# A change to a kernel

A Trainium2 kernel in raw Bass. Each change is traced through the code before it is run; then its result is given, and at the end why.

## The inputs

From the reference program:

~~~python
D_MODEL = 1024
BATCH = 1
SEQ = 512
DEPTH = 1
CHUNK = 64
D_MIX = D_MODEL
RET_WIDTH = D_MIX // 2
RET_HEADS = 4
RET_HEAD_DIM = RET_WIDTH // RET_HEADS
POOL_WIDTH = D_MIX - RET_WIDTH
POOL_WINDOWS = (2, 4, 8, 16)
POOL_GROUPS = len(POOL_WINDOWS)
POOL_GROUP_WIDTH = POOL_WIDTH // POOL_GROUPS
D_IN = 4 * RET_WIDTH + POOL_WIDTH
ROPE_BASE = 10000.0
N_EXPERTS = 32
TOP_K = 4
D_FF_EXPERT = D_MODEL
SWIGLU_LIMIT = 7.0
SWIGLU_ALPHA = 1.702
MOE_BLOCK = 128
EPS = 1e-6
kernel_name = "hybrid_retention_pool_moe_block"
_drawn_inputs = setup_inputs
def setup_inputs(seed: int = 0) -> dict:
    key = jax.random.key(seed)
    ks = jax.random.split(key, 16)
    f32 = jnp.float32
    L, E, D, F = DEPTH, N_EXPERTS, D_MODEL, D_FF_EXPERT
    return {
        "x": jax.random.normal(ks[0], (BATCH, SEQ, D), f32),
        "norm_mix_w": 1.0 + 0.02 * jax.random.normal(ks[1], (L, D), f32),
        "w_in": jax.random.normal(ks[2], (L, D, D_IN), f32) * D ** -0.5,
        "ret_norm_w": 1.0 + 0.02 * jax.random.normal(ks[3], (L, RET_WIDTH), f32),
        "w_pool": jax.random.normal(ks[4], (L, POOL_GROUPS, POOL_GROUP_WIDTH, POOL_GROUP_WIDTH), f32) * POOL_GROUP_WIDTH ** -0.5,
        "pool_scale": 1.0 + 0.02 * jax.random.normal(ks[5], (L, POOL_WIDTH), f32),
        "w_out": jax.random.normal(ks[6], (L, D_MIX, D), f32) * D_MIX ** -0.5,
        "norm_ffn_w": 1.0 + 0.02 * jax.random.normal(ks[7], (L, D), f32),
        "w_router": jax.random.normal(ks[8], (L, D, E), f32) * D ** -0.5,
        "b_router": 0.01 * jax.random.normal(ks[9], (L, E), f32),
        "w_gu": jax.random.normal(ks[10], (L, E, D, 2 * F), f32) * D ** -0.5,
        "b_gu": 0.02 * jax.random.normal(ks[11], (L, E, 2 * F), f32),
        "w_down": jax.random.normal(ks[12], (L, E, F, D), f32) * F ** -0.5,
        "b_down": 0.02 * jax.random.normal(ks[13], (L, E, D), f32),
        "norm_final_w": 1.0 + 0.02 * jax.random.normal(ks[14], (D,), f32),
    }
def setup_inputs(seed=0):
    import zlib
    import numpy as np
    out = dict(_drawn_inputs(seed))
    spreads = {}
    factors = {'ret_norm_w': 3.325, 'b_gu': 6.197, 'b_down': 7.044, 'norm_final_w': 2.87}
    for name, (base, spread) in spreads.items():
        noise = np.random.default_rng([zlib.crc32(name.encode()), seed]).standard_normal(out[name].shape)
        drawn = base * np.exp(spread * noise) if base else spread * noise
        out[name] = __import__('jax').numpy.asarray(drawn.astype(out[name].dtype))
    for name, factor in factors.items():
        out[name] = (out[name] * factor).astype(out[name].dtype)
    return out
~~~

## The kernel

This version passes the check below. Parts that the changes do not touch are left out, as marked.

~~~python
from contextlib import ExitStack
import concourse.bass as bass
from concourse import mybir
ALU = mybir.AluOpType
ACT = mybir.ActivationFunctionType
AX_X = mybir.AxisListType.X
F32 = mybir.dt.float32
BF16 = mybir.dt.bfloat16
F16 = mybir.dt.float16
I32 = mybir.dt.int32
U32 = mybir.dt.uint32
P = 128
CAP = 88
# ... lines 14 to 20 left out
SCALE_W = 32.0
SCALE_A = 64.0
SCALE_G = 1024.0
UNSCALE = 1.0 / (SCALE_X * SCALE_W)
def build_program(nc, x, norm_mix_w, w_in, ret_norm_w, w_pool, pool_scale, w_out, norm_ffn_w, w_router,
                  b_router, w_gu, b_gu, w_down, b_down, norm_final_w, rope, decay, small, zeros, out):
    _, S, D = x.shape
    E = w_router.shape[2]
    F = w_down.shape[2]
    NT = S // P
    KD = D // P
    W = w_in.shape[2] // 5
    H = W // P
    NF = 2 * F // P
    BLOCKS = -(-S // CAP)
    RANKS = BLOCKS * CAP
# ... lines 37 to 44 left out
    GB = 4
    PER = NF // GB
    assert D == F and W == 512 and H == 4 and NT == 4 and GU_CH == 8 and S == 512 and PER * CAP <= 512 and CAP <= P - E
    x_kept = nc.dram_tensor("x_kept", [S, D], F32, kind="Internal").ap()
    planes = nc.dram_tensor("planes", [ROWS_K, D], F32, kind="Internal").ap()
    nothing = nc.dram_tensor("nothing", [1, P], F32, kind="Internal").ap()
    with ExitStack() as ctx:
        def sb(name, shape, dt=F32):
            return ctx.enter_context(nc.sbuf_tensor(name, shape, dt))
        def sem(name):
            return ctx.enter_context(nc.semaphore(name))
        ring = sb("ring", [P, CH, SLOT])
        arena = sb("arena", [P, 24160])
# ... lines 58 to 63 left out
        reg_vg = region(2048 + 2048 + 2560)
# ... lines 65 to 86 left out
        parts = reg_vg[:, 0:4096].bitcast(F16).rearrange("p (i t d) -> p i t d", i=2, t=NT)
        nf_row = reg_vg[:, 4096:5120]
        h2T = reg_d.rearrange("p (b k c) -> p b k c", b=2, k=KD)
# ... lines 90 to 95 stand in the diff
        onehot = reg_p[:, 2048:2048 + NT * CAP // 2].bitcast(F16).rearrange("p (t c) -> p t c", t=NT)
        is_kth = reg_p[:, 2304:2816].rearrange("p (t k e) -> p t k e", t=NT, k=TOP_K)
        of_kth = reg_p[:, 2816:3328].rearrange("p (t k e) -> p t k e", t=NT, k=TOP_K)
        BD = P - E
        y_last = reg_p[:, 3328:4352]
        wg = reg_p[:, 4352:4352 + NT * P].rearrange("p (t c) -> p t c", t=NT)
# ... lines 102 to 107 stand in the diff
        iota32 = sm[:, 256:288]
        token = sm[:, 288:288 + NT]
        no_row = sm[:, 298:299]
        corr = sm[:, 320:384].rearrange("p (g c) -> p g c", g=H)
        ranks = sm[:, 384:384 + RANKS]
# ... lines 113 to 140 left out
        rank1 = sb("rank1", [P, E, NT])
# ... lines 142 to 150 left out
        ps = ctx.enter_context(nc.psum_tensor("ps", [P, 8, 512], F32))
# ... lines 152 to 243 left out
        routed = sem("routed")
# ... lines 245 to 249 left out
        act32_ready = sem("act32_ready")
        ah_ready = sem("ah_ready")
        chunk_used = sem("chunk_used")
# ... lines 253 to 259 left out
        act_ready = sem("act_ready")
        row_ready = sem("row_ready")
        meta_made = sem("meta_made")
        meta_done = sem("meta_done")
        meta_ready = sem("meta_ready")
# ... lines 265 to 271 stand in the diff
                                              "glu", "lin", "prod", "sig", "act32", "ah", "act",
                                              "row", "stored", "meta_done", "meta", "pad")}
        more_loaded = [sem(f"more_loaded{s}") for s in range(RAW)]
        passed = sem("passed")
        tail_loaded = sem("tail_loaded")
        wg_turned = sem("wg_turned")
        wgT_ready = sem("wgT_ready")
# ... lines 279 to 302 left out
        total = reg_vg[:, 0:4096].rearrange("p (t d) -> p t d", t=NT)
        def pair(i):
            return raw(raw_slot(E // 2, 0, DN_CH + i)).rearrange("p (k d) -> p k d", k=2)
        def qk_tile(i, n):
            return (qT if n < 4 else kT)[:, i, :, (n % 4) * P:(n % 4 + 1) * P]
        def phase(c):
            return (c - DN_CH) % RAW
# ... lines 310 to 323 left out
        def nth(s, c):
            return CH * s + c - DN_CH
# ... lines 326 to 341 left out
        ROWS = ps[0:CAP, 4:6, :]
# ... lines 343 to 364 left out
        def pe_bias(pe, e):
            for b in range(GB):
                for j in range(PER):
                    pe.matmul(GU[:, b, j * CAP:(j + 1) * CAP], bgu_parts[:, gu_cols(b, j)],
                              own[:, bass.ds(e, 1)].to_broadcast([P, CAP]), start=(j == 0), stop=False,
                              skip_group_check=True)
        def pe_gu(pe, slot, q, k, b):
            for j in range(PER):
# ... lines 373 to 384 stand in the diff
            return dve.tensor_tensor(
                onehot, ranks[:, bass.ds(first_rank, CAP)].unsqueeze(1).to_broadcast([P, NT, CAP]),
                rank1[:, bass.ds(e, 1), :].rearrange("p a t -> p (a t)").unsqueeze(2).to_broadcast([P, NT, CAP]),
                ALU.is_equal)
        def act_xT(act, q, i):
            src = (MISC if i == 0 else YT)[:, :, 0:4 * CAP]
            return act.activation(xT[:, q, i].rearrange("p (a k) c -> p a (k c)", a=2), src, ACT.Copy)
# ... lines 392 to 403 left out
        def dve_glu(dve):
            return dve.tensor_scalar(gub[:, :, 0], GU[:, :, 0:2 * CAP], LIM, UNSCALE, ALU.min, ALU.mult)
        def dve_lin(dve):
            return dve.tensor_scalar(gub[:, :, 1], GU[:, :, 2 * CAP:4 * CAP], LIM, -LIM, ALU.min, ALU.max)
        def dve_prod(dve):
# ... lines 409 to 419 stand in the diff
            return act.activation(rows[0:CAP, half * 512:(half + 1) * 512], ROWS[:, half, :], ACT.Copy, scale=scale)
        def most_slots(eng):
            eng.wait_ge(counts_ready, 1)
            return eng.value_load(count_max_i[0:1, 0:1], min_val=0, max_val=S)
        def ending(eng, most, rest, block, skip_block, setup=None):
            with eng.If(most <= CAP):
                rest()
            with eng.Else():
                if setup:
                    setup()
                with eng.Fori(0, E) as e:
                    c = eng.value_load(count_i[0:1, bass.ds(e, 1)], min_val=0, max_val=S)
                    with eng.Fori(1, BLOCKS) as b:
                        with eng.If(c > b * CAP):
                            block(e, b, e * (BLOCKS - 1) + b)
                            eng.sem_inc(passed, 1)
# ... lines 436 to 444 left out
        def _(sp):
# ... lines 446 to 457 left out
            for c in range(1, 5):
# ... lines 459 to 465 left out
                if c == 1:
                    sp.dma_start(reg_r[:, 0:1024], rope).then_inc(rope_loaded, 16)
                    sp.dma_start(reg_d, decay).then_inc(dec_loaded, 16)
                    sp.dma_start(rw_sb, ret_norm_w[0:1, :].to_broadcast([P, W])).then_inc(rw_loaded, 16)
                    sp.dma_start(wp_sb, w_pool[0].rearrange("g c d -> c g d")).then_inc(wpool_loaded, 16)
                    sp.dma_start(wr_sb[:, :, :], w_router[0].rearrange("(k p) e -> p k e", p=P)).then_inc(router_loaded, 16)
                    sp.dma_start(br_sb[:, :], b_router[0:1, :].to_broadcast([P, E])).then_inc(router_loaded, 16)
# ... lines 473 to 477 left out
            def chunk(h, q, c):
                s = 2 * h + q
                slot = raw_slot(h, q, c)
# ... lines 481 to 484 left out
                else:
                    sp.wait_ge(low_ready, nth(s, c) - SLOTS + 1)
                ins = load_gu(sp, c, s, slot) if c < GU_CH else load_dn(sp, c - GU_CH, s - 1, slot)
                ins.then_inc(slot_loaded[slot], 16)
# ... lines 489 to 499 left out
            for k in range(TOP_K):
                sp.dma_start(planes[k * S:(k + 1) * S, :], zeros).then_inc(zeroed, 16)
# ... lines 502 to 510 left out
            def keep(i):
                for t in (2 * i, 2 * i + 1):
                    sp.wait_ge(x2_ready, t + 1)
                    sp.dma_start(x_kept[t * P:(t + 1) * P, :], x_sb[:, t, :]).then_inc(kept_stored[i], 16)
# ... lines 515 to 530 left out
            for j in range(DN_CH):
                slot = raw_slot(E // 2, 0, j)
                sp.wait_ge(low_ready, nth(E, j) - SLOTS + 1)
                load_dn(sp, j, E - 1, slot).then_inc(slot_loaded[slot], 16)
# ... lines 535 to 543 left out
                sp.wait_ge(more["stored"], 16 * n)
            def skip(n):
                for s in range(RAW):
# ... lines 547 to 557 stand in the diff
                for t in range(NT):
                    sp.wait_ge(out_ready, t + 1)
                    sp.dma_start(out_d[:, t, :], total[:, t, :]).then_inc(out_stored, 16)
# ... lines 561 to 563 left out
        def _(pool):
# ... lines 565 to 567 left out
            pool.tensor_tensor(win_half(win_split(1)[:, 1], 1), win_half(win(1), 1), win_half(win_split(1)[:, 0], 1),
                               ALU.subtract).then_inc(win_pool_low, 1)
            pool.wait_ge(rw_loaded, 16)
            for t in range(NT):
                pool.wait_ge(silu_ready, t + 1)
                pool.tensor_tensor(gate_sb[:, t, :], gate_sb[:, t, :], rw_sb, ALU.mult).then_inc(gate_ready, 1)
            step = 0
            pool.wait_ge(pad_ready, 1)
            for n, g in enumerate(reversed(range(H))):
# ... lines 577 to 581 left out
                while w < WINDOWS[g]:
# ... lines 583 to 587 left out
                    pool.wait_ge(pool_step, step)
# ... lines 589 to 594 left out
            pool.tensor_copy(slot_row[64:SCAT, :], no_row[64:SCAT, :].to_broadcast([SCAT - 64, E]))\
                .then_inc(spare_placed, 1)
            pool.tensor_copy(more_row[64:SCAT, :], no_row[64:SCAT, :]).then_inc(spare_placed, 1)
            pool.wait_ge(zeroed, 16 * TOP_K)
            def add_rows(e):
                if e:
# ... lines 601 to 611 stand in the diff
                pool.wait_ge(zeroed, 16 * TOP_K)
                pool.wait_ge(more["pad"], n)
# ... lines 614 to 616 left out
            def skip(n):
                pool.sem_inc(more["pad"], 1)
# ... lines 619 to 625 stand in the diff
            act.dma_start(nm_row, norm_mix_w[0:1, :].to_broadcast([P, D])).then_inc(nm_loaded, 16)
            act.dma_start(sm[:, :], small).then_inc(small_loaded, 16)
# ... lines 628 to 651 left out
            def high_win(c):
# ... lines 653 to 658 left out
                for half in (0, 1):
# ... lines 660 to 666 left out
                    act.activation(win_half(win_split(c)[:, 0], half), win_half(win(c), half), ACT.Copy,
                                   scale=SCALE_W).then_inc(win_high, 1)
            def high_win0(half):
                act.wait_ge(win_loaded[0] if half else win0_loaded, 16)
                act.activation(win_half(win_split(0)[:, 0], half), win_half(win(0), half), ACT.Copy,
                               scale=SCALE_W).then_inc(win_high, 1)
# ... lines 673 to 702 left out
            def high_wout(half, piece):
# ... lines 704 to 708 left out
                act.activation(wout_piece(wout_split(half)[:, 0], piece), wout_piece(wout(half), piece), ACT.Copy,
                               scale=SCALE_W).then_inc(wout_high, 1)
# ... lines 711 to 716 left out
            for h in range(H):
# ... lines 718 to 723 left out
                if h == H - 1:
                    act.dma_start(nf_row, norm_ffn_w[0:1, :].to_broadcast([P, D])).then_inc(nf_loaded, 16)
# ... lines 726 to 729 left out
            for h in range(H):
                act.wait_ge(mix_turned, h + 1)
                act.wait_ge(z_done, 20)
                act.activation(mixT[:, 0, h, :], bank(("mix", h)), ACT.Copy, scale=SCALE_X).then_inc(mix_high, 1)
# ... lines 734 to 746 left out
            def high_part(t):
                act.wait_ge(xn2_ready, t + 1)
                act.activation(parts[:, 0, t, :], xn2[:, t % 2], ACT.Copy, scale=SCALE_X).then_inc(hi_ready, 1)
# ... lines 750 to 757 left out
            def high(h, q, c):
                r = raw_slot(h, q, c)
                act.wait_ge(slot_loaded[r], loaded(h, q, c))
                act.wait_ge(chunk_used, nth(2 * h + q, c) - RAW + 1)
                act_high(act, phase(c), r).then_inc(high_ready, 1)
# ... lines 763 to 768 left out
            for t in range(NT):
# ... lines 770 to 772 left out
                if t == 1:
                    act.wait_ge(bgu_loaded, 32)
                    act.activation(bgu_parts[0:64, :], bgu_raw, ACT.Copy, scale=SCALE_W).then_inc(bgu_high, 1)
# ... lines 776 to 784 left out
            def slots(e):
                act.wait_ge(meta_done, e + 1)
                if isinstance(e, int) and e == 0:
                    act.wait_ge(spare_placed, 2)
# ... lines 789 to 793 left out
            act.dma_start(fin_w, norm_final_w.rearrange("(a d) -> a d", a=1).to_broadcast([P, D])).then_inc(tail_loaded, 16)
            act.dma_start(y_last[BD:P, :], b_down[0]).then_inc(tail_loaded, 16)
            def finish_rows(e, done, first=False):
                act.wait_ge(chunk_used, done)
                act.wait_ge(meta_ready, e + 1)
                if first:
                    act.wait_ge(pad_cleared, 2)
                else:
                    act.wait_ge(scattered, 16 * e)
                for half in range(2):
                    act_row(act, half, y_row, slot_gate[0:CAP, bass.ds(e, 1)]).then_inc(row_ready, 1)
            def sigmoid(e):
                act.wait_ge(glu_ready, e + 1)
# ... lines 807 to 813 stand in the diff
                columns(s, q, 0)
                if not last:
                    slots(s)
                high(h, q, 1)
                sigmoid(s - 1)
                high(h, q, 2)
                high(h, q, 3)
                finish_rows(s - 2, nth(s, 0), first)
                high(h, q, 4)
# ... lines 823 to 850 left out
            high(0, 1, 10)
            high(0, 1, 11)
# ... lines 853 to 856 left out
                stage(h, 1)
            stage(E // 2 - 1, 0)
# ... lines 859 to 871 stand in the diff
                act_row(act, half, y_last, 1.0 / (SCALE_A * SCALE_W)).then_inc(row_ready, 1)
# ... lines 873 to 879 stand in the diff
                    if c >= RAW:
                        act.wait_ge(more["used"], CH * (n - 1) + c - RAW + 1)
                    act_high(act, c % RAW, c % RAW).then_inc(more["high"], 1)
                for i in (1, 0):
                    act.wait_ge(more["gathered"], 2 * n - i)
                    act_xT(act, 0, i).then_inc(more["xT"], 1)
# ... lines 886 to 892 left out
                act_ah(act).then_inc(more["ah"], 1)
# ... lines 894 to 901 left out
            def skip(n):
                act.sem_inc(more["high"], CH)
                for k in ("meta", "sig", "ah"):
                    act.sem_inc(more[k], 1)
                act.sem_inc(more["row"], 1)
                act.sem_inc(more["xT"], 2)
# ... lines 908 to 916 left out
        def _(pe):
# ... lines 918 to 933 left out
            def half_k(n, c, ks):
                for k in ks:
                    for step, (i, j) in enumerate(((0, 0), (0, 1), (1, 0))):
                        if c < 4:
                            lhsT, rhs = hT[:, i, k, (n % 4) * P:(n % 4 + 1) * P], win_split(c)[:, j, k * W:(k + 1) * W]
                        else:
                            col = k * W + (H - 1 - (n - 16)) * P
# ... lines 941 to 1027 left out
            def project(m):
                t, half = m // 2, m % 2
                take(pe, ("out", m))
                for n in range(KD):
# ... lines 1032 to 1035 left out
                    col = (k % H) * D + half * 512
# ... lines 1037 to 1093 left out
            def gate_up(s, q, k, c):
                pe.wait_ge(low_ready, nth(s, c) + 1)
                for b in range(GB):
                    mm = pe_gu(pe, phase(c), q, k, b)
                mm.then_inc(chunk_used, 1)
# ... lines 1099 to 1105 stand in the diff
                pe_bias(pe, s)
                pe.wait_ge(xT_ready, 2 * s + 2)
                for k in range(4):
                    gate_up(s, q, k, k)
                if not last:
                    pe.wait_ge(meta_ready, s + 1)
                gate_up(s, q, 4, 4)
                pe.wait_ge(row_ready, 2 * s - 2)
# ... lines 1114 to 1122 left out
                pe.wait_ge(act_ready, s)
# ... lines 1124 to 1130 left out
            pe.wait_ge(routed, 1)
# ... lines 1132 to 1150 left out
            pe.wait_ge(act_ready, 1)
# ... lines 1152 to 1155 left out
            for h in range(2, E // 2 - 1):
                stage(2 * h, 0)
# ... lines 1158 to 1167 stand in the diff
            pe.wait_ge(act_ready, E)
# ... lines 1169 to 1176 stand in the diff
                pe_meta(pe, e).then_inc(more["meta_done"], 1)
                for i in (1, 0):
                    pe_gather(pe, i).then_inc(more["gathered"], 1)
                pe_bias(pe, e)
                pe.wait_ge(more["xT"], 2 * n)
                for k in range(KD):
                    pe.wait_ge(more["low"], CH * (n - 1) + k + 1)
                    for i in range(GB):
# ... lines 1185 to 1187 left out
                for j in range(DN_CH):
                    pe.wait_ge(more["low"], CH * (n - 1) + GU_CH + j + 1)
                    for f in (2 * j, 2 * j + 1):
                        mm = pe_down(pe, (GU_CH + j) % RAW, f)
                    mm.then_inc(more["used"], 1)
                pe.wait_ge(more["stored"], 16 * n)
            def skip(n):
                pe.sem_inc(more["gathered"], 2)
# ... lines 1196 to 1214 stand in the diff
            steps = [0]
            def step(ins):
                ins.then_inc(dve_step, 1)
                steps[0] += 1
                dve.wait_ge(dve_step, steps[0])
# ... lines 1220 to 1232 left out
            def low_h(t):
                for i in range(2):
                    dve.wait_ge(h_high, 2 * t + i + 1)
                    ins = dve.scalar_tensor_tensor(
# ... lines 1237 to 1241 left out
                    dve.sem_inc(hT_ready, 1)
            def low_win(c, half):
                dve.wait_ge(win_high, 2 * c + half + 1)
                dve.scalar_tensor_tensor(win_half(win_split(c)[:, 1], half), win_half(win(c), half), SCALE_W,
                                         win_half(win_split(c)[:, 0], half), ALU.mult, ALU.subtract).then_inc(win_low, 1)
            def first_norm(t):
# ... lines 1248 to 1250 left out
                dve.scalar_tensor_tensor(xn1[:, t % 2], x_sb[:, t, :], rstd[:, t, 0:1], nm_row,
                                         ALU.mult, ALU.mult).then_inc(xn_ready, 1)
# ... lines 1253 to 1263 left out
            def rotate(n):
# ... lines 1265 to 1276 left out
                ins = dve.tensor_tensor(tmp[:, :, 64:128], zz[:, :, 0:64], sb_[:, :, 64:128], ALU.mult)
                free(ins, ("z", n))
                emptied(dve, ("z", n))
                dve.tensor_tensor(dst, dst, tmp, ALU.add).then_inc(rot_ready, 1)
            def silu(t):
                dve.wait_ge(sig_gate, t + 1)
                ins = dve.scalar_tensor_tensor(gate_sb[:, t, :], bank(("z", 8 + t)), UNSCALE, gate_sb[:, t, :],
# ... lines 1284 to 1286 left out
                dve.sem_inc(silu_ready, 1)
            def decayed(h):
# ... lines 1289 to 1291 left out
                for i in range(NT):
                    n = S - i * P
                    dve.wait_ge(scores_done, NT * h + i + 1)
                    ins = dve.tensor_tensor(sT[:, h % 2, off:off + n], bank(("s", h, i))[:, 0:n], dec[:, h, 0:n], ALU.mult)
# ... lines 1296 to 1298 left out
                dve.sem_inc(sT_ready, NT)
            def head_norm(h):
                inverse_root(4 + h, NT, P)
                dve.wait_ge(gate_ready, NT)
                for j in range(NT):
                    ins = dve.scalar_tensor_tensor(
# ... lines 1305 to 1308 left out
                dve.sem_inc(mixtok_ready, 1)
# ... lines 1310 to 1314 left out
            def qk_low(n):
                dve.wait_ge(qk_high, n + 1)
                ins = dve.scalar_tensor_tensor(qk_tile(1, n), bank(("qk", n)).rearrange("p (h c) -> p h c", h=H), SCALE_X,
# ... lines 1318 to 1320 left out
            dve.tensor_scalar(ps_w[:, :], ps_w[:, :], SCALE_X, None, ALU.mult).then_inc(scale_made, 1)
# ... lines 1322 to 1345 left out
            def pooled(n):
# ... lines 1347 to 1349 left out
                dve.scalar_tensor_tensor(pT[:, g, PADS:PADS + S], s[:, PADS:PADS + S], 1.0 / WINDOWS[g],
                                         pT[:, g, PADS:PADS + S], ALU.mult, ALU.subtract).then_inc(pooled_ready, 1)
# ... lines 1352 to 1376 left out
            def residual(t):
                for half in range(2):
# ... lines 1379 to 1381 left out
                    ins = dve.scalar_tensor_tensor(xs, bank(("out", m)), UNSCALE, xs, ALU.mult, ALU.add)
# ... lines 1383 to 1385 left out
                dve.sem_inc(x2_ready, 1)
            def normed(t):
# ... lines 1388 to 1390 left out
                dve.scalar_tensor_tensor(xn2[:, t % 2], x_sb[:, t, :], rstd[:, 8 + t, 0:1], nf_row,
                                         ALU.mult, ALU.mult).then_inc(xn2_ready, 1)
            def low_part(t):
                dve.wait_ge(hi_ready, t + 1)
                dve.scalar_tensor_tensor(parts[:, 1, t, :], xn2[:, t % 2], SCALE_X, parts[:, 0, t, :],
                                         ALU.mult, ALU.subtract).then_inc(parts_ready, 1)
                dve.wait_ge(parts_ready, t + 1)
            def low(h, q, c):
                dve.wait_ge(high_ready, nth(2 * h + q, c) + 1)
                dve_low(dve, phase(c), raw_slot(h, q, c)).then_inc(low_ready, 1)
            def choose(t):
# ... lines 1402 to 1404 left out
                ins = dve.tensor_tensor(logit[:, t, :], bank(("log", t, 0))[:, 0:E], br_sb[:, :], ALU.add)
# ... lines 1406 to 1414 left out
                dve.tensor_scalar(negmax[:, t:t + 1], top8[:, t, 0:1], -1.0, None, ALU.mult).then_inc(top_ready, 1)
            for n in range(4):
                low(0, 0, DN_CH + n)
            for t in range(NT):
                if t == NT - 1:
                    dve.memset(late[64:P, :], 0.0)
                    dve.wait_ge(bgu_high, 1)
                    dve.scalar_tensor_tensor(bgu_parts[32:64, :], bgu_raw[32:64, :], SCALE_W, bgu_parts[32:64, :],
                                             ALU.mult, ALU.subtract).then_inc(bgu_ready, 1)
                residual(t)
                if t == 0:
                    dve.memset(y_last[64:BD, :], 0.0).then_inc(pad_cleared, 1)
# ... lines 1427 to 1444 left out
            dve.sem_inc(counts_ready, 1)
            low(0, 0, DN_CH + 4)
            low(0, 0, DN_CH + 5)
            def gates_and_meta():
# ... lines 1449 to 1453 left out
                step(dve.tensor_tensor(of_kth, is_kth, gates[:, :, :].unsqueeze(3).to_broadcast(every), ALU.mult))
                step(dve.tensor_reduce(gdense, of_kth.rearrange("p t k e -> p t e k"), AX_X, ALU.add))
                step(dve.tensor_scalar(meta[:, :, :, 0], gdense.rearrange("p t e -> p e t"), SCALE_G, None, ALU.mult))
                step(dve.scalar_tensor_tensor(meta[:, :, :, 1], gdense.rearrange("p t e -> p e t"), SCALE_G,
                                              meta[:, :, :, 0], ALU.mult, ALU.subtract))
                kth = of_kth[:, :, 0, :]
                step(dve.scalar_tensor_tensor(kth, is_kth[:, :, 2, :], 2.0, is_kth[:, :, 1, :], ALU.mult, ALU.add))
                step(dve.scalar_tensor_tensor(kth, is_kth[:, :, 3, :], 3.0, kth, ALU.mult, ALU.add))
# ... lines 1462 to 1473 stand in the diff
                    dve.wait_ge(act_ready, e)
                dve_glu(dve).then_inc(glu_ready, 1)
                dve_lin(dve).then_inc(gu_taken, 1)
            def multiplied(e):
                dve.wait_ge(glu_ready, e + 1)
                dve.wait_ge(gu_taken, e + 1)
                dve_prod(dve).then_inc(prod_ready, 1)
            def activated(e):
                dve.wait_ge(prod_ready, e + 1)
                dve.wait_ge(sig_ready, e + 1)
# ... lines 1484 to 1490 stand in the diff
            def stage(h, q, last=False):
                s = 2 * h + q
                low(h, q, 0)
                multiplied(s - 1)
                low(h, q, 1)
                low(h, q, 2)
                activated(s - 1)
                low(h, q, 3)
                if not last:
# ... lines 1500 to 1502 left out
                act_low_part(s - 1)
                for c in range(6, 10):
                    low(h, q, c)
# ... lines 1506 to 1511 stand in the diff
                    taken(s, nth(s, GU_CH))
                    low(h, q, 11)
            gates_and_meta()
# ... lines 1515 to 1521 stand in the diff
            taken(0, GU_CH, first=True)
            low(0, 1, 3)
            low(0, 1, 4)
            multiplied(0)
            low(0, 1, 5)
            activated(0)
# ... lines 1528 to 1534 left out
            taken(1, nth(1, GU_CH))
            low(0, 1, 11)
            stage(1, 0)
            stage(1, 1)
            with dve.Fori(2, E // 2 - 1) as h:
                stage(h, 0)
# ... lines 1541 to 1550 stand in the diff
            def one(e, b, n):
                dve_onehot(dve, e, b * CAP).then_inc(more["onehot"], 1)
                for c in range(GU_CH):
                    dve.wait_ge(more["high"], CH * (n - 1) + c + 1)
# ... lines 1555 to 1565 left out
                dve_al(dve).then_inc(more["act"], 1)
                for c in range(GU_CH, CH):
                    dve.wait_ge(more["high"], CH * (n - 1) + c + 1)
                    dve_low(dve, c % RAW, c % RAW).then_inc(more["low"], 1)
                dve.wait_ge(more["stored"], 16 * n)
            def skip(n):
                dve.sem_inc(more["low"], CH)
                for k in ("onehot", "glu", "lin", "prod", "act32", "act"):
                    dve.sem_inc(more[k], 1)
            def last_activated():
                dve.wait_ge(act_ready, E)
            most = most_slots(dve)
            done = steps[0]
            def rest():
# ... lines 1580 to 1589 stand in the diff
                        xs = total[:, t, half * 512:(half + 1) * 512]
                        dve.tensor_tensor(xs, ps[:, 2 * t + half, :], xs, ALU.add).then_inc(acc_ready, 1)
                def finish(t):
# ... lines 1593 to 1606 stand in the diff
def shape_constants(seq):
    import numpy as np
    half = P // 2
# ... lines 1610 to 1657 left out
~~~

## The check

Each version is built for the chip and then run in the instruction-level simulator with its race detector on. The run must end, and the outputs must be finite and agree with the reference within bounds. A version can fail by a data race, a semaphore race, a deadlock, NaN or inf, wrong values, a read of memory that it has not written, or a refusal by the build. The simulator fills memory that was never written with NaN and refuses most reads of bytes that still belong to an earlier tile.

## Change 1, to the kernel above

~~~diff
--- before.py
+++ after.py
@@ -90,6 +90,7 @@
         xn2 = reg_r.rearrange("p (b c) -> p b c", b=2)
         xT = reg_h[:, 0:2 * KD * CAP].bitcast(F16).rearrange("p (q i k c) -> p q i k c", q=2, i=2, k=KD)
         actT = reg_h[:, 1408:1408 + KD * CAP].bitcast(F16).rearrange("p (i k c) -> p i k c", i=2, k=KD)
+        last_actT = xT[:, 0]
         gub = reg_h[:, 2112:2112 + NF * CAP].rearrange("p (b h c) -> p b h c", b=GB, h=2)
         sig = reg_d[:, 1024:1024 + KD * CAP].rearrange("p (b c) -> p b c", b=GB)
         y_row = reg_p[:, 1024:2048]
@@ -102,6 +103,9 @@
         gdense = wg[:, :, BD:P]
         wgT = reg_d[:, 512:512 + S]
         fin_w = reg_r[:, 0:1024]
+        y_last2 = reg_vg[:, 4096:5120]
+        wg2 = reg_vg[:, 5120:5120 + NT * CAP].rearrange("p (t c) -> p t c", t=NT)
+        wgT2 = reg_vg[:, 5632:5632 + S]
         sm = sb("sm", [P, small.shape[1]])
         ident = sm[:, 0:128]
         tri_f = sm[:, 128:256]
@@ -265,7 +269,9 @@
         spare_placed = sem("spare_placed")
         kept_stored = [sem(f"kept_stored{i}") for i in range(2)]
         zeroed = sem("zeroed")
-        kept_loaded = [sem(f"kept_loaded{t}") for t in range(NT)]
+        last_gated = sem("last_gated")
+        last_marked = sem("last_marked")
+        summed = sem("summed")
         pair_loaded = [sem(f"pair_loaded{i}") for i in range(2 * NT)]
         scattered = sem("scattered")
         more = {k: sem(f"more_{k}") for k in ("high", "low", "used", "onehot", "gathered", "xT",
@@ -373,12 +379,13 @@
                 mm = product(pe, GU[:, b, j * CAP:(j + 1) * CAP], split_of(slot), gu_cols(b, j), xT[:, q], k,
                              False, k == KD - 1)
             return mm
-        def pe_down(pe, slot, f):
+        def pe_down(pe, slot, f, a=None):
             w = split_of(slot)
+            a = actT if a is None else a
             for half in range(2):
                 col = (f % 2) * D + half * 512
                 for n, (i, j) in enumerate(((0, 0), (0, 1), (1, 0))):
-                    mm = pe.matmul(ROWS[:, half, :], actT[:, j, f, :], w[:, i, col:col + 512], start=f == 0 and n == 0,
+                    mm = pe.matmul(ROWS[:, half, :], a[:, j, f, :], w[:, i, col:col + 512], start=f == 0 and n == 0,
                                    stop=f == KD - 1 and n == 2, skip_group_check=True)
             return mm
         def dve_onehot(dve, e, first_rank):
@@ -409,11 +416,13 @@
             return dve.scalar_tensor_tensor(gub[:, :, 1], gub[:, :, 1], 1.0 / UNSCALE, gub[:, :, 0], ALU.add, ALU.mult)
         def dve_act32(dve):
             return dve.scalar_tensor_tensor(gub[:, :, 1], gub[:, :, 1], SCALE_A * UNSCALE, sig, ALU.mult, ALU.mult)
-        def act_ah(act):
-            return act.activation(actT[:, 0].rearrange("p (b j) c -> p b (j c)", b=GB), gub[:, :, 1], ACT.Copy)
-        def dve_al(dve):
-            return dve.tensor_tensor(actT[:, 1].rearrange("p (b j) c -> p b (j c)", b=GB), gub[:, :, 1],
-                                     actT[:, 0].rearrange("p (b j) c -> p b (j c)", b=GB), ALU.subtract)
+        def act_ah(act, a=None):
+            a = actT if a is None else a
+            return act.activation(a[:, 0].rearrange("p (b j) c -> p b (j c)", b=GB), gub[:, :, 1], ACT.Copy)
+        def dve_al(dve, a=None):
+            a = actT if a is None else a
+            return dve.tensor_tensor(a[:, 1].rearrange("p (b j) c -> p b (j c)", b=GB), gub[:, :, 1],
+                                     a[:, 0].rearrange("p (b j) c -> p b (j c)", b=GB), ALU.subtract)
         def act_sig(act):
             return act.activation(sig, gub[:, :, 0], ACT.Sigmoid, scale=ALPHA)
         def act_row(act, half, rows, scale):
@@ -547,11 +556,11 @@
                     sp.sem_inc(more_loaded[s], 32)
             def rest():
                 sp.wait_ge(gathered, 2 * E)
-                for t in range(NT):
-                    sp.dma_start(total[:, t, :], x_kept[t * P:(t + 1) * P, :]).then_inc(kept_loaded[t], 16)
-                sp.wait_ge(scattered, 16 * (E - 1))
+                sp.wait_ge(scattered, 16 * (E - 2))
                 for i in range(2 * NT):
                     t, k = i // 2, 2 * (i % 2)
+                    if k == 0:
+                        sp.dma_start(total[:, t, :], x_kept[t * P:(t + 1) * P, :]).then_inc(pair_loaded[i], 16)
                     sp.wait_ge(low_ready, nth(E, DN_CH + i) - SLOTS + 1)
                     src = planes.rearrange("(k t p) d -> t p k d", k=TOP_K, t=NT)[t, :, k:k + 2, :]
                     sp.dma_start(pair(i), src).then_inc(pair_loaded[i], 16)
@@ -601,11 +610,20 @@
                     pool.wait_ge(scattered, 16 * e)
                 pool.wait_ge(row_ready, 2 * e + 2)
                 pool_scatter(pool, slot_row[0:SCAT, e:e + 1]).then_inc(scattered, 16)
-            for e in range(E - 1):
+            pool.wait_ge(spare_placed, 2)
+            pool.wait_ge(routed, 1)
+            pool.memset(wg[:, :, CAP:BD], 0.0).then_inc(last_gated, 1)
+            for n, gate in enumerate((wg[:, :, 0:CAP], wg2)):
+                pool.wait_ge(last_marked, n + 1)
+                pool.wait_ge(last_gated, n + 1)
+                pool.tensor_tensor(gate, gate, gdense[:, :, E - 1 - n].unsqueeze(2).to_broadcast([P, NT, CAP]), ALU.mult)\
+                    .then_inc(last_gated, 1)
+            pool.wait_ge(last_gated, 3)
+            for e in range(E - 2):
                 add_rows(e)
             most = most_slots(pool)
             def last_added():
-                pool.wait_ge(scattered, 16 * (E - 1))
+                pool.wait_ge(scattered, 16 * (E - 2))
             def one(e, b, n):
                 pool.wait_ge(more["meta"], n)
                 pool.tensor_tensor(pool_pad[0:64, :], no_row[0:64, :], no_row[0:64, :], ALU.add)                    .then_inc(more["pad"], 1)
@@ -619,7 +637,15 @@
                 pool.dma_start(nothing, small[0:1, 0:P]).then_inc(more["stored"], 16)
                 pool.wait_ge(more["stored"], 16 * n)
             def rest():
-                pool.nop()
+                n = 0
+                for t in range(NT):
+                    for i, k in ((0, 0), (0, 1), (1, 0))[:3 if t >= 2 else 2]:
+                        pool.wait_ge(pair_loaded[2 * t + i], 16 if i else 32)
+                        if n:
+                            pool.wait_ge(summed, n)
+                        pool.tensor_tensor(total[:, t, :], total[:, t, :], pair(2 * t + i)[:, k, :], ALU.add)\
+                            .then_inc(summed, 1)
+                        n += 1
             ending(pool, most, rest, one, skip, last_added)
         @block.scalar
         def _(act):
@@ -807,7 +833,7 @@
                 act_sig(act).then_inc(sig_ready, 1)
             def act_high_part(e):
                 act.wait_ge(act32_ready, e + 1)
-                act_ah(act).then_inc(ah_ready, 1)
+                act_ah(act, last_actT if isinstance(e, int) and e == E - 1 else None).then_inc(ah_ready, 1)
             def stage(h, q, first=False, last=False):
                 s = 2 * h + q
                 high(h, q, 0)
@@ -859,13 +885,16 @@
             stage(E // 2 - 1, 1, last=True)
             sigmoid(E - 1)
             high(E // 2, 0, 0)
-            finish_rows(E - 2, nth(E, 0))
+            high(E // 2, 0, 1)
             act_high_part(E - 1)
-            high(E // 2, 0, 1)
+            act.wait_ge(chunk_used, nth(E, 0))
+            for half in range(2):
+                act_row(act, half, y_last2, 1.0 / (SCALE_A * SCALE_W)).then_inc(row_ready, 1)
             high(E // 2, 0, 2)
             high(E // 2, 0, 3)
             act.wait_ge(wg_turned, 1)
             act.activation(wgT, ps[:, 0, :], ACT.Copy).then_inc(wgT_ready, 1)
+            act.activation(wgT2[0:CAP, :], ps[0:CAP, 1, :], ACT.Copy).then_inc(wgT_ready, 1)
             act.wait_ge(pad_cleared, 2)
             act.wait_ge(chunk_used, CH * E)
             for half in range(2):
@@ -873,7 +902,7 @@
             act.activation(std[:, 15, 0:1], eps_t[:, :], ACT.Sqrt).then_inc(root_table, 1)
             most = most_slots(act)
             def last_added():
-                act.wait_ge(scattered, 16 * (E - 1))
+                act.wait_ge(scattered, 16 * (E - 2))
             def one(e, b, n):
                 def more_high(c):
                     act.wait_ge(more_loaded[c % RAW], 32 * n - 32 + 16 * (c // RAW) + 16)
@@ -1099,7 +1128,7 @@
             def down(s, j, c):
                 pe.wait_ge(low_ready, nth(s, c) + 1)
                 for f in (2 * j, 2 * j + 1):
-                    mm = pe_down(pe, phase(c), f)
+                    mm = pe_down(pe, phase(c), f, last_actT if s == E else None)
                 mm.then_inc(chunk_used, 1)
             def stage(s, q, last=False, more_meta=True):
                 pe.wait_ge(gu_taken, s)
@@ -1158,10 +1187,11 @@
                 stage(2 * h + 1, 1)
             stage(E - 2, 0, more_meta=False)
             stage(E - 1, 1, last=True)
-            pe.wait_ge(routed, 2)
+            pe.wait_ge(last_gated, 3)
             pe.wait_ge(gu_taken, E)
             for t in range(NT):
-                mm = pe.transpose(ps[:, 0, t * P:(t + 1) * P], wg[:, t, :], ident)
+                pe.transpose(ps[:, 0, t * P:(t + 1) * P], wg[:, t, :], ident)
+                mm = pe.transpose(ps[0:CAP, 1, t * P:(t + 1) * P], wg2[:, t, :], ident)
             mm.then_inc(wg_turned, 1)
             most = most_slots(pe)
             pe.wait_ge(row_ready, 2 * E - 2)
@@ -1169,8 +1199,8 @@
             for j in range(DN_CH):
                 down(E, j, j)
             def last_added():
-                pe.wait_ge(scattered, 16 * (E - 1))
-                pe.wait_ge(wgT_ready, 1)
+                pe.wait_ge(scattered, 16 * (E - 2))
+                pe.wait_ge(wgT_ready, 2)
                 pe.wait_ge(row_ready, 2 * E)
             def one(e, b, n):
                 pe.wait_ge(more["onehot"], n)
@@ -1196,19 +1226,24 @@
                 pe.sem_inc(more["meta_done"], 1)
                 pe.sem_inc(more["used"], CH)
             def rest():
-                pe.wait_ge(wgT_ready, 1)
-                for t in range(NT):
-                    pe.wait_ge(pair_loaded[2 * t + 1], 16)
-                    if t == 2:
-                        pe.wait_ge(row_ready, 2 * E)
+                pe.wait_ge(wgT_ready, 2)
+                def before_last(t):
                     for half in range(2):
-                        pe.matmul(ps[:, 2 * t + half, :], ident, pair(2 * t + 1)[:, 1, half * 512:(half + 1) * 512],
-                                  start=True, stop=False)
-                    pe.wait_ge(tail_loaded, 32)
-                    pe.wait_ge(row_ready, 2 * E)
+                        pe.matmul(ps[:, 2 * t + half, :], wgT2[0:CAP, t * P:(t + 1) * P],
+                                  y_last2[0:CAP, half * 512:(half + 1) * 512], start=True, stop=False)
+                def last(t):
                     for half in range(2):
                         pe.matmul(ps[:, 2 * t + half, :], wgT[:, t * P:(t + 1) * P],
                                   y_last[:, half * 512:(half + 1) * 512], start=False, stop=True).then_inc(bias_done, 1)
+                before_last(0)
+                before_last(1)
+                pe.wait_ge(tail_loaded, 32)
+                pe.wait_ge(row_ready, 2 * E)
+                last(0)
+                last(1)
+                for t in (2, 3):
+                    before_last(t)
+                    last(t)
             ending(pe, most, rest, one, skip, last_added)
         @block.vector
         def _(dve):
@@ -1462,12 +1497,11 @@
                 step(dve.scalar_tensor_tensor(meta[:, :, :, 2], kth.rearrange("p t e -> p e t"), float(S),
                                               token.unsqueeze(1).to_broadcast([P, E, NT]), ALU.mult, ALU.add))
                 dve.sem_inc(routed, 1)
-            def last_gates():
-                step(dve.memset(wg[:, :, 0:BD], 0.0))
-                step(dve.tensor_tensor(wg[:, :, 0:CAP], ranks[:, 0:CAP].unsqueeze(1).to_broadcast([P, NT, CAP]),
-                                       rank1[:, E - 1, :].unsqueeze(2).to_broadcast([P, NT, CAP]), ALU.is_equal))
-                step(dve.tensor_tensor(wg[:, :, 0:CAP], wg[:, :, 0:CAP], gdense[:, :, E - 1].unsqueeze(2).to_broadcast([P, NT, CAP]), ALU.mult))
-                dve.sem_inc(routed, 1)
+            def last_marks():
+                for n, gate in enumerate((wg[:, :, 0:CAP], wg2)):
+                    dve.tensor_tensor(gate, ranks[:, 0:CAP].unsqueeze(1).to_broadcast([P, NT, CAP]),
+                                      rank1[:, E - 1 - n, :].unsqueeze(2).to_broadcast([P, NT, CAP]), ALU.is_equal)\
+                        .then_inc(last_marked, 1)
             def taken(e, done, first=False):
                 dve.wait_ge(chunk_used, done)
                 if not first:
@@ -1484,7 +1518,7 @@
                 dve_act32(dve).then_inc(act32_ready, 1)
             def act_low_part(e):
                 dve.wait_ge(ah_ready, e + 1)
-                dve_al(dve).then_inc(act_ready, 1)
+                dve_al(dve, last_actT if isinstance(e, int) and e == E - 1 else None).then_inc(act_ready, 1)
             def next_onehot(e):
                 dve.wait_ge(meta_done, e)
                 dve_onehot(dve, e, 0).then_inc(onehot_ready, 1)
@@ -1506,6 +1540,8 @@
                 if last:
                     taken(s, nth(s, GU_CH))
                     low(h, q, 10)
+                    multiplied(s)
+                    activated(s)
                     low(h, q, 11)
                 else:
                     low(h, q, 10)
@@ -1515,7 +1551,7 @@
             low(0, 0, 10)
             low(0, 0, 11)
             next_onehot(1)
-            last_gates()
+            last_marks()
             low(0, 1, 0)
             low(0, 1, 1)
             low(0, 1, 2)
@@ -1541,10 +1577,8 @@
                 stage(h, 1)
             stage(E // 2 - 1, 0)
             stage(E // 2 - 1, 1, last=True)
-            multiplied(E - 1)
-            activated(E - 1)
+            act_low_part(E - 1)
             low(E // 2, 0, 0)
-            act_low_part(E - 1)
             low(E // 2, 0, 1)
             low(E // 2, 0, 2)
             low(E // 2, 0, 3)
@@ -1580,10 +1614,11 @@
                 steps[0] = done
                 dve.wait_ge(tail_loaded, 32)
                 def add_planes(t):
-                    step(dve.tensor_tensor(total[:, t, :], total[:, t, :], pair(2 * t)[:, 0, :], ALU.add))
-                    step(dve.tensor_tensor(total[:, t, :], total[:, t, :], pair(2 * t)[:, 1, :], ALU.add))
                     dve.wait_ge(pair_loaded[2 * t + 1], 16)
-                    step(dve.tensor_tensor(total[:, t, :], total[:, t, :], pair(2 * t + 1)[:, 0, :], ALU.add))
+                    dve.wait_ge(summed, (2, 4, 7, 10)[t])
+                    if t < 2:
+                        step(dve.tensor_tensor(total[:, t, :], total[:, t, :], pair(2 * t + 1)[:, 0, :], ALU.add))
+                    step(dve.tensor_tensor(total[:, t, :], total[:, t, :], pair(2 * t + 1)[:, 1, :], ALU.add))
                 def add_last(t):
                     for half in range(2):
                         dve.wait_ge(bias_done, 2 * t + half + 1)
@@ -1593,14 +1628,18 @@
                     inverse_root(12 + t, 1, D)
                     dve.scalar_tensor_tensor(total[:, t, :], total[:, t, :], rstd[:, 12 + t, 0:1], fin_w,
                                              ALU.mult, ALU.mult).then_inc(out_ready, 1)
-                for t in range(NT):
-                    dve.wait_ge(kept_loaded[t], 16)
-                    dve.wait_ge(pair_loaded[2 * t], 16)
-                    add_planes(t)
-                    add_last(t)
-                    if t >= 1:
-                        finish(t - 1)
-                finish(NT - 1)
+                add_planes(0)
+                add_planes(1)
+                add_last(0)
+                add_planes(2)
+                add_last(1)
+                finish(0)
+                add_planes(3)
+                add_last(2)
+                finish(1)
+                add_last(3)
+                finish(2)
+                finish(3)
             ending(dve, most, rest, one, skip, last_activated)
 _INS = ['x', 'norm_mix_w', 'w_in', 'ret_norm_w', 'w_pool', 'pool_scale', 'w_out', 'norm_ffn_w', 'w_router',
         'b_router', 'w_gu', 'b_gu', 'w_down', 'b_down', 'norm_final_w']
~~~

### Trace

1. Hunks in order.
- Names: `last_actT = xT[:, 0]`; `y_last2` (reg_vg 4096:5120), `wg2` (5120:5472), `wgT2` (5632:6144).
- Semaphores: four `kept_loaded` go; `last_gated`, `last_marked`, `summed` come.
- Helpers: `pe_down`, `act_ah`, `dve_al` take an optional operand.
- SP `rest`: waits for 16*(E-2) scatters and loads `total` under `pair_loaded[2t]`.
- Pool: zero fill and gate products, 30 scatters, ten plane additions.
- ACT: ah of expert 31 into `last_actT`, expert 30's rows into `y_last2`, second transposed copy in bank 1.
- PE: bank 1 transposes, `down` with s == E, two matmul terms per output bank.
- DVE: `last_marks`, earlier `multiplied`/`activated`, reordered `rest`.

2. Space. `reg_vg` has 2048+2048+2560 = 6656 columns; `total` ends at 4096, `y_last2` at 5120, `wg2` at 5120+4*88 = 5472, `wgT2` at 6144. No overlap among them. `y_last2` covers `nf_row`, whose last reader is `normed(3)`; that precedes all expert matmuls. The earlier owner of 5120:6656 is in lines left out. `nf_row` is loaded only at the last retention head, and `wg2` is first written after routing, so nothing printed shows a live tenant.

3. Does `s == E` in PE `down` meet a loop register? ACT and DVE guard with `isinstance(e, int)`, PE does not. PE's loop is `for h in range(2, E // 2 - 1): stage(2 * h, 0)`, a Python loop, so s is an int. Only `down(E, j, j)` takes the new operand.

4. Is `last_actT` free? Expert 31 has q=1 and reads `xT[:, 1]`; `xT[:, 0]` was last read by expert 30's gate/up. ACT writes after `act32_ready` reaches 32, behind DVE `taken(31)`, which waits `chunk_used` nth(31, 8). PE's matmuls finish in program order, so stage 30's reads are over. Low half: `dve_al` waits `ah_ready` 32; PE waits `act_ready` E. The shape [P, 2, 8, 88] equals that of `actT`.

5. Does the DVE reorder make a cycle? In the last stage DVE runs low 10, `multiplied(31)`, `activated(31)` (needs `sig_ready` 32), then low 11. ACT issues `sigmoid(31)` after its stage, whose high 11 waits `chunk_used` for the chunk RAW earlier. Two loads per ring semaphore per 12-chunk block (`sem_inc(more_loaded[s], 32)`) give RAW = 6, so chunk 5 is required, not 11. `sigmoid(31)` then needs `glu_ready` 32, already given by `taken`. No cycle there.

6. Next link: DVE `act_low_part(31)` precedes low(E,0), and ACT runs high(E,0), high(E,1) before `act_high_part(31)`. High(E,1) needs stage 31 chunk 7 used; PE can do that without low(E,0). SP's loads for those chunks need lows SLOTS earlier; SLOTS itself is left out, but low 11 is already done. ACT then waits `chunk_used` nth(E,0) = 380, which needs low 11, issued before the DVE wait. The chain moves.

7. Row counts. `finish_rows(30)` made two `row_ready` increments; the new loop also makes two, reaching 2E-2 = 62 before `down(E)`. The dropped waits are `meta_ready` 31 and `scattered` 480: the first guarded `slot_gate`, now unread; the second guarded `y_row`, now unwritten. Waiting for 480 would still be legal after 30 scatters. All printed waits are lowered to 16*30.

8. Gate matrices. Pool memset gives `last_gated` 1; product 0 waits `last_marked` 1 and `last_gated` 1, gives 2; product 1 waits 2 and 2, gives 3. `last_marked` comes from DVE alone, in order. Memset columns 88:96 are disjoint from marks 0:88, and `gdense` 96:128 is complete at `routed` 1. Columns n=0 and n=1 use experts 31 and 30, matching `y_last` and `y_last2`. Could Pool stall a peer here? DVE `last_marks` needs `meta_done` 1; its spare rows are placed earlier, so no scatter is due yet.

9. PE and banks. Transposes write banks 0 and 1 after `gu_taken` 32; that increment is on `dve_lin`, after `dve_glu`, so GU reads are over. Output [88,128] from [128,88] fits. ACT copies both after `wg_turned`, whose increment sits on the last transpose. `wgT_ready` 2 precedes the banks' reuse.
The `rest` matmuls: `before_last` with start=True, `last` with stop=True, per bank. Banks 4,5 are written after `row_ready` 64, when ACT has read ROWS. Opening banks 0 to 3 together is safe because the Trainium skill's PSUM page says a `first_mm` clear stays within its own 2 KiB bank. K=88 operands start at partition 0 and are fully written.

10. Does expert 30 receive its bias? `wg` columns 96:128 carry `gdense` for all 32 experts against `b_down`, so yes; the scale 1/(SCALE_A*SCALE_W) matches expert 31's. Its plane rows stay zero, so nothing is counted twice.

11. Final sums. Two DMAs share `pair_loaded[2t]`; Pool waits for 32, the full total, so partial completion of both cannot satisfy it. Loads of `total` follow `gathered` 64, so `parts` is dead. Pool does 2, 2, 3, 3 additions: summed 2, 4, 7, 10, the tuple DVE waits on. For t=0, DVE adds planes 2 and 3; for t=2 Pool has added plane 2 and DVE adds plane 3. Each of four planes is added once. The Trainium skill's GPSIMD page warns that consecutive Pool instructions are not a barrier between cores; `wait_ge(summed, n)` separates them anyway. Operands are all SBUF.

12. DVE order: last additions 0,1, finish 0, 2, 1, 3, 2, 3 keep the earlier sequence of `acc_ready` and finishes; `bias_done` rises 1..8 in the same order. Semaphores fall by one net.

13. Weighing: no fault found. The riskiest new access is ACT writing `last_actT` ahead of the down products of expert 30; `act.wait_ge(act32_ready, e + 1)` orders it behind the reads of `xT[:, 0]`, and PE still reads the untouched `actT`. Residual risk lies in the unseen tenants of reg_vg 5120:6656. Forecast: the version should pass.

Verdict before the run: it passes the check (chance of passing: 85 in 100).

### Result

The version passed the check.

## Why change 1 passed

A near version failed with a data race:

~~~text
RaceCondition: Single-core race (core 0)
WRITE(arena) without proper synchronization with prior op READ(arena) which is PE instruction #17347, but this WRITE is only synchronized with PE instructions through #17341.
Prior Instruction I-20039 :  PE Matmult out=[dt.float32@ps_set+2560:[[4096, 88], [1, 512]]] in=[dt.float16@ring_set+27136:[[49152, 128], [1, 512]], dt.float16@arena_set+11008:[[48320, 128], [1, 88]]] start_tensor_calc=False stop_tensor_calc=False tile_size=(128, 128) tile_position=(0, 0) 
[cut]
~~~

From that version to this one:

~~~diff
--- before.py
+++ after.py
@@ -91,4 +91,5 @@
         xT = reg_h[:, 0:2 * KD * CAP].bitcast(F16).rearrange("p (q i k c) -> p q i k c", q=2, i=2, k=KD)
         actT = reg_h[:, 1408:1408 + KD * CAP].bitcast(F16).rearrange("p (i k c) -> p i k c", i=2, k=KD)
+        last_actT = xT[:, 0]
         gub = reg_h[:, 2112:2112 + NF * CAP].rearrange("p (b h c) -> p b h c", b=GB, h=2)
         sig = reg_d[:, 1024:1024 + KD * CAP].rearrange("p (b c) -> p b c", b=GB)
@@ -379,10 +380,11 @@
                              False, k == KD - 1)
             return mm
-        def pe_down(pe, slot, f):
+        def pe_down(pe, slot, f, a=None):
             w = split_of(slot)
+            a = actT if a is None else a
             for half in range(2):
                 col = (f % 2) * D + half * 512
                 for n, (i, j) in enumerate(((0, 0), (0, 1), (1, 0))):
-                    mm = pe.matmul(ROWS[:, half, :], actT[:, j, f, :], w[:, i, col:col + 512], start=f == 0 and n == 0,
+                    mm = pe.matmul(ROWS[:, half, :], a[:, j, f, :], w[:, i, col:col + 512], start=f == 0 and n == 0,
                                    stop=f == KD - 1 and n == 2, skip_group_check=True)
             return mm
@@ -415,9 +417,11 @@
         def dve_act32(dve):
             return dve.scalar_tensor_tensor(gub[:, :, 1], gub[:, :, 1], SCALE_A * UNSCALE, sig, ALU.mult, ALU.mult)
-        def act_ah(act):
-            return act.activation(actT[:, 0].rearrange("p (b j) c -> p b (j c)", b=GB), gub[:, :, 1], ACT.Copy)
-        def dve_al(dve):
-            return dve.tensor_tensor(actT[:, 1].rearrange("p (b j) c -> p b (j c)", b=GB), gub[:, :, 1],
-                                     actT[:, 0].rearrange("p (b j) c -> p b (j c)", b=GB), ALU.subtract)
+        def act_ah(act, a=None):
+            a = actT if a is None else a
+            return act.activation(a[:, 0].rearrange("p (b j) c -> p b (j c)", b=GB), gub[:, :, 1], ACT.Copy)
+        def dve_al(dve, a=None):
+            a = actT if a is None else a
+            return dve.tensor_tensor(a[:, 1].rearrange("p (b j) c -> p b (j c)", b=GB), gub[:, :, 1],
+                                     a[:, 0].rearrange("p (b j) c -> p b (j c)", b=GB), ALU.subtract)
         def act_sig(act):
             return act.activation(sig, gub[:, :, 0], ACT.Sigmoid, scale=ALPHA)
@@ -830,5 +834,5 @@
             def act_high_part(e):
                 act.wait_ge(act32_ready, e + 1)
-                act_ah(act).then_inc(ah_ready, 1)
+                act_ah(act, last_actT if isinstance(e, int) and e == E - 1 else None).then_inc(ah_ready, 1)
             def stage(h, q, first=False, last=False):
                 s = 2 * h + q
@@ -1125,5 +1129,5 @@
                 pe.wait_ge(low_ready, nth(s, c) + 1)
                 for f in (2 * j, 2 * j + 1):
-                    mm = pe_down(pe, phase(c), f)
+                    mm = pe_down(pe, phase(c), f, last_actT if s == E else None)
                 mm.then_inc(chunk_used, 1)
             def stage(s, q, last=False, more_meta=True):
@@ -1515,5 +1519,5 @@
             def act_low_part(e):
                 dve.wait_ge(ah_ready, e + 1)
-                dve_al(dve).then_inc(act_ready, 1)
+                dve_al(dve, last_actT if isinstance(e, int) and e == E - 1 else None).then_inc(act_ready, 1)
             def next_onehot(e):
                 dve.wait_ge(meta_done, e)
~~~

The weak spot is `act_high_part(E - 1)`, which this change lets ACT issue ahead of `act.wait_ge(chunk_used, nth(E, 0))`. In the kernel before the change `finish_rows(E - 2, nth(E, 0))` came first, and its wait for 380 used chunks covered every down product of expert 30, so refilling `actT` was safe.

After the move, the waits before the write reach only 376: `high(E // 2, 0, 1)` needs 381 - 6 + 1, and `taken(31, nth(31, 8))` needs 376. That covers the gate and up chunks of expert 31. The four down chunks, 376 to 379, may still be reading `actT`.

The near version wrote `actT` there. Its message names a PE read of arena in a matmul with 88 output rows at `ps_set+2560`, the second half of `ROWS`, and a WRITE synchronized only through #17341 while the read is #17347. If numbering is consecutive, #17347 is the sixth matmul of f = 0, reading `actT[:, 0]`. The writer is likely `act_ah`; the cut message does not name it.

`last_actT = xT[:, 0]` removes the overlap: expert 31 reads `xT[:, 1]`, and expert 30's reads of `xT[:, 0]` end before 376. `pe_down` for s == E reads the same buffer. The message shows the rule: a write must be synchronized after another engine's earlier reads of the same bytes.

The trace in hindsight. The forecast was right. Step 4 decided it, with step 13 naming the risk: "PE still reads the untouched `actT`". The recounts agree: nth(31, 8) = 376, nth(E, 0) = 380, `row_ready` 62 and 64, `scattered` 480, `summed` 2, 4, 7, 10. Step 7 listed the dropped waits without saying that the moved 380 wait had guarded `actT`; the near run shows that it did. Steps 2 and 6 rested partly on left-out lines: the earlier tenants of `reg_vg` 5120:6656 and the value of `SLOTS`. The pass shows that neither caused a fault in this simulated run; it does not give the value of `SLOTS`. The `Else` path of `ending` is not shown to have run, and chip behaviour is not run.

To carry over. When a write is moved ahead of a semaphore wait on its engine, recount which reads the remaining waits cover; if some reads of the old buffer are left out, check that the write, its later readers and its companion write all use bytes whose last reads are covered.
